# A change to a kernel

A Trainium2 kernel in raw Bass. Each change is traced through the code before it is run; then its result is given, and at the end why.

## The inputs

From the reference program:

~~~python
D_MODEL = 1024
BATCH = 1
SEQ = 256
DEPTH = 1
CHUNK = 64
N_META = 16
Q_BLOCK = 128
HEAD_DIM = 64
N_HEADS_FOX = 8
N_HEADS_SB = 8
WIDTH_FOX = N_HEADS_FOX * HEAD_DIM
WIDTH_SB = N_HEADS_SB * HEAD_DIM
D_FF = 2816
CONV_WIDTH = 3
EPS = 1e-6
SPLIT_SIZES = (WIDTH_FOX, WIDTH_FOX, WIDTH_FOX, N_HEADS_FOX,
               WIDTH_SB, WIDTH_SB, WIDTH_SB, D_MODEL, D_MODEL)
PROJ_WIDTH = sum(SPLIT_SIZES)
SPLIT_POINTS = tuple(sum(SPLIT_SIZES[:i + 1]) for i in range(len(SPLIT_SIZES) - 1))
PLE_DIM = 256
N_DIFF_HEADS = 8
DIFF_HEAD_DIM = 64
DIFF_V_DIM = 2 * DIFF_HEAD_DIM
N_RET_HEADS = 4
RET_KEY_DIM = 128
RET_VAL_DIM = 2 * RET_KEY_DIM
D_FF_2 = 4 * D_MODEL
RET_CHUNK = 128
DIFF_QK_W = N_DIFF_HEADS * 2 * DIFF_HEAD_DIM
DIFF_V_W = N_DIFF_HEADS * DIFF_V_DIM
RET_QK_W = N_RET_HEADS * RET_KEY_DIM
RET_V_W = N_RET_HEADS * RET_VAL_DIM
D_IN = sum(IN_SPLITS)
_drawn_inputs = setup_inputs
def setup_inputs(seed=0):
    out = dict(first_inputs(seed))
    for name, value in second_inputs(seed + 1).items():
        if name != "x":
            out[name + "_2"] = value
    return out
def setup_inputs(seed=0):
    import zlib
    import numpy as np
    out = dict(_drawn_inputs(seed))
    spreads = {}
    factors = {'conv_b': 3.039,
     'g_mix_2': 5.298,
     'lam_q1_2': 200.0,
     'lam_k1_2': 5.993,
     'lam_q2_2': 40.84,
     'lam_k2_2': 23.877,
     'g_diff_sub_2': 190.3,
     'g_ret_sub_2': 37.996,
     'g_mlp_2': 13.837,
     'g_ple_2': 200.0,
     'w_ple_gate_2': 31.568,
     'p_2': 8.0,
     'w_ple_2': 8.0}
    for name, (base, spread) in spreads.items():
        noise = np.random.default_rng([zlib.crc32(name.encode()), seed]).standard_normal(out[name].shape)
        drawn = base * np.exp(spread * noise) if base else spread * noise
        out[name] = __import__('jax').numpy.asarray(drawn.astype(out[name].dtype))
    for name, factor in factors.items():
        out[name] = (out[name] * factor).astype(out[name].dtype)
    return out
~~~

## The kernel

This version passes the check below. Parts that the changes do not touch are left out, as marked.

~~~python
from contextlib import ExitStack
import numpy as np
import concourse.bass as bass
from concourse import mybir
P = 128
F32 = mybir.dt.float32
F32R = mybir.dt.float32r
ALU = mybir.AluOpType
ACT = mybir.ActivationFunctionType
AX = mybir.AxisListType
EXP_SET = "natural_log_exp_and_others"
SIG_SET = "sigmoid_and_others"
GELU_SET = "gelu_apprx_tanh_and_others"
NM = 16
L = 272
T0 = 14
LQ = L - T0
# ... lines 18 to 25 left out
NRAW, NHL = 4, 4
# ... lines 27 to 35 left out
def up1(j, half):
    return B_FF + 2 * j + max(0, j - LAG1) + half
def down1(d):
    return B_FF + 2 * min(d + LAG1 + 1, FF1) + d
def up2(j):
    return B_FF2 + j + max(0, j - LAG2)
def down2(d):
    return B_FF2 + min(d + LAG2 + 1, FF2) + d
N_IN, N_MIX1, N_UP1, N_IN2, N_MIX2, N_UP2, N_GATE = range(7)
Q_MIX1, Q_UP2, Q_FIN = 0, 5, 10
def hi_count(i):
    return i + 1 - hid_count(i)
def by_vector(i):
    return i in (1, 4) or i > B_VA + 3 and i % 8 == 3 and i < B_GP
def hid_count(i):
    return sum(by_vector(j) for j in range(i + 1))
N_GATES = 16
# ... lines 53 to 58 stand in the diff
DIFF_AT = [6, 10, 14, 18, 24, 28, 34, 38]
# ... lines 60 to 67 stand in the diff
C_SEL = C_MMASK + 128
NCST = C_SEL + 8
COL_G1, COL_G2, COL_G3, COL_GMIX, COL_GMLP, COL_GPLE, COL_GFIN = (8 * i for i in range(7))
COL_BF, COL_GDIFF, COL_GRET, COL_EPS = 56, 57, 58, 66
COL_CONV = 67
COL_F = COL_CONV + 4 * 2 * FF1 + 1
NCOL = COL_F + 8 * KT
X_PART = (0, 0, 1, 1, 1, 1, 1, 1)
CK = ((0, 144), (144, 416))
DK = ((0, 128), (128, 384))
def program(nc, wts, xT, cst, fcst, lamv, pT, out):
    ctx = ExitStack()
    with ctx:
        def sb(name, shape, dt=F32):
            return ctx.enter_context(nc.sbuf_tensor(name, shape, dt))
        def sem(name):
            return ctx.enter_context(nc.semaphore(name))
        raw = sb("raw", [P, NRAW, 1024])
        wh = sb("wh", [P, NHL, 1024], F32R)
        wl = sb("wl", [P, NHL, 1024], F32R)
        xc = sb("xc", [P, KT + KT * L])
        g0 = xc[:, 0:KT]
        hT = xc[:, KT:KT + KT * L].rearrange("p (k t) -> p k t", k=KT)
        xnh = sb("xnh", [P, KT, L], F32R)
        xnl = sb("xnl", [P, KT, L], F32R)
        a1h = sb("a1h", [P, KT, LQ], F32R)
        a1l = sb("a1l", [P, KT, LQ], F32R)
        a2h = sb("a2h", [P, KT, S], F32R)
        a2l = sb("a2l", [P, KT, S], F32R)
        qk = sb("qk", [P, 16, L])
        va = sb("va", [P, 12, 512])
        gt = sb("gt", [P, 16, LQ])
        gr = sb("gr", [P, KT, S])
        work = sb("work", [P, 8, 418])
        tmpb = sb("tmpb", [P, 6, L])
        rb = sb("rb", [P, 2, L])
        small = sb("small", [P, 64])
        smallh = sb("smallh", [P, 2, 64])
        ccol = sb("ccol", [P, NCOL])
        csb = sb("csb", [P, NCST])
        onesb = sb("onesb", [P, 128])
        cfh = a2h[0:104, :, :].rearrange("p a b -> p (a b)")[:, 0:L]
        selr = sb("selr", [104, 8], F32R)
# ... lines 111 to 116 stand in the diff
        kb = gr[:, 1:7, :].rearrange("p a b -> p (a b)").rearrange("p (m t) -> p m t", m=4)
        bank = [ctx.enter_context(nc.psum_tensor(f"bank{i}", [P, 512], F32)) for i in range(8)]
# ... lines 119 to 125 stand in the diff
        mmask = csb[:, C_MMASK:C_MMASK + 128]
        eps = ccol[:, COL_EPS:COL_EPS + 1]
        b8 = ccol[0:8, COL_BF:COL_BF + 1]
        nc_sb = tmpb[0:8, 5, :]
        s_raw = [sem(f"s_raw{i}") for i in range(NRAW)]
        s_x = [sem("s_x0"), sem("s_x1")]
        s_h0, s_h1, s_l0, s_l1 = sem("s_h0"), sem("s_h1"), sem("s_l0"), sem("s_l1")
        s_col, s_cst, s_lam, s_p, s_out = sem("s_col"), sem("s_cst"), sem("s_lam"), sem("s_p"), sem("s_out")
        s_init, s_pad = sem("s_init"), sem("s_pad")
        s_hi, s_hid, s_lo, s_blk = sem("s_hi"), sem("s_hid"), sem("s_lo"), sem("s_blk")
        s_sqa, s_sqd, s_sq, s_sqp = sem("s_sqa"), sem("s_sqd"), sem("s_sq"), sem("s_sqp")
        s_sum, s_ln, s_rs = sem("s_sum"), sem("s_ln"), sem("s_rs")
        s_xhi, s_xlo = sem("s_xhi"), sem("s_xlo")
        s_meta, s_vm = sem("s_meta"), sem("s_vm")
        s_rtc0 = sem("s_rtc0")
# ... lines 141 to 151 stand in the diff
        s_mt, s_an, s_hd = sem("s_mt"), sem("s_an"), sem("s_hd")
        s_rtc, s_u = sem("s_rtc"), sem("s_u")
        s_cv, s_ca, s_cb, s_gl, s_gv = (sem(f"s_{n}") for n in ("cv", "ca", "cb", "gl", "gv"))
        s_zh, s_zl, s_down = sem("s_zh"), sem("s_zl"), sem("s_down")
        s_lmd, s_lma = sem("s_lmd"), sem("s_lma")
        s_ds, s_db, s_dm, s_de, s_dn, s_dt, s_dc = (sem(f"s_{n}") for n in ("ds", "db", "dm", "de", "dn", "dt", "dc"))
        s_do, s_dx, s_dsq, s_dss, s_dv, s_dl = (sem(f"s_{n}") for n in ("do", "dx", "dsq", "dss", "dv", "dl"))
        s_dp, s_dr, s_dw, s_dh, s_ya = (sem(f"s_{n}") for n in ("dp", "dr", "dw", "dh", "ya"))
        s_rz, s_rp, s_ro, s_ry, s_rq, s_rss, s_rln, s_rrs, s_rn = (
            sem(f"s_{n}") for n in ("rz", "rp", "ro", "ry", "rq", "rss", "rln", "rrs", "rn"))
        s_rqa, s_pt = sem("s_rqa"), sem("s_pt")
        s_sg, s_sm, s_sh, s_yr = sem("s_sg"), sem("s_sm"), sem("s_sh"), sem("s_yr")
        s_x2, s_ph, s_pl, s_pp, s_rl, s_zq, s_x3 = (sem(f"s_{n}") for n in ("xm2", "ph", "pl", "pp", "rl", "zq", "x3"))
        s_gq, s_gg, s_gm, s_xf, s_y, s_yd, s_sqf, s_yt = (sem(f"s_{n}") for n in ("gq", "gg", "gm", "xf", "y", "yd", "sqf", "yt"))
        s_oa, s_od = sem("s_oa"), sem("s_od")
        def ev1(t):
# ... lines 168 to 173 left out
        xk = lambda k: hT[:, k, NM:L]
        pp = lambda k: gt[:, k, 0:S]
        GATE2 = lambda m: gt[:, 8 + m, 0:S] if m < 8 else va[:, m // 2, (m % 2) * 256:(m % 2) * 256 + 256]
        QR = lambda h: va[:, 8 + h // 2, (h % 2) * 256:(h % 2) * 256 + 256]
        KR = lambda h: va[:, 10 + h // 2, (h % 2) * 256:(h % 2) * 256 + 256]
        B_S, B_T, B_O = (3, 4), (5, 6), 7
        B_Z = lambda h: 3 + h % 4
        SB_A = lambda h: work[:, 2 * (h % 4), 0:418]
        SB_E = lambda h: work[:, 2 * (h % 4) + 1, 0:418]
# ... lines 183 to 187 left out
        p_in = va[:, 0, :].rearrange("p (k t) -> p k t", k=2)
# ... lines 189 to 191 left out
        r_ret = lambda h: work[:, 4 * (h % 2) + 1, 0:S]
        MIX_BANK = (0, 1, 2, 3, 4, 5, 6, 4)
        r_tok = small[:, 58:60]
        r_tok0 = smallh[:, 0, 16:22]
        R_AT = ((0, 128), (128, 128), (NM, 128), (NM + 128, 128), (S, NM), (0, NM))
        GATE_BANK, B_GS = (1, 3, 4, 5, 7, 4, 5, 7), 6
        YT = lambda b, half: bank[2 * b + half]
        r_fin = small[:, 56:58]
        def tensor_engine(e):
            def mm(o, lhsT, rhs, start, stop):
                return e.matmul(o, lhsT, rhs, start=start, stop=stop, skip_group_check=True)
# ... lines 203 to 267 left out
                        if kk:
                            t.then_inc(s_blk, 1)
                        if pump:
                            pump(2 * q + kk)
            e.wait_ge(s_init, 1)
            warm(10, 6)
            def input_sum(n):
                if n == 6:
                    e.wait_ge(s_sq, 3)
                    mm(bank[7][:, 0:L], ones, qk[:, 0, :], True, True).then_inc(s_sum, 1)
            values(B_VB, (1, 2), (0, 128), 0, meta=0, m0=128, pump=input_sum)
            values(B_VA, (4, 5), (NM, NM + 128), 0, meta=3)
            def sb_scores(pair):
                h0 = 2 * pair
                e.wait_ge(*ev1(1 + 2 * pair))
                e.wait_ge(*ev1(2 + 2 * pair))
# ... lines 284 to 290 stand in the diff
                    for h in (h0, h0 + 1):
                        rows = slice(64 * (h % 2), 64 * (h % 2) + 64)
                        t = mm(bank[B_Z(h)][:, a:b], kb[rows, pair, 128 * c:128 * c + 128], qk[rows, pair, q0:LQ], c == 0, False)
# ... lines 294 to 307 stand in the diff
                if pair:
                    e.wait_ge(s_olo, pair)
                for c, (q0, a, b) in enumerate(SB_CK):
                    for h in (2 * pair, 2 * pair + 1):
                        lo = 64 * (h % 2)
                        t = mm(o[lo:lo + 64, q0:LQ], va[:, c, h * 64:h * 64 + 64], SB_E(h)[:, a:b], c == 0, c == 2)
                        if c == 2:
                            t.then_inc(s_av, 1)
# ... lines 316 to 330 stand in the diff
                    selh = csb[0:8, C_SEL + h:C_SEL + h + 1]
                    t = mm(o, selh.to_broadcast([8, 2]), nc_sb[:, 0:NM], False, True)
                t.then_inc(s_mb, 1)
            def meta_turn():
                w = work[0:2, 3, 0:128]
                e.wait_ge(s_md, 7)
                for h in range(8):
                    t = mm(bank[B_T[0]][0:NM, 2 * h:2 * h + 2], w[:, h * NM:(h + 1) * NM], ident[0:2, 0:2], h == 0, h == 7)
                t.then_inc(s_mtr, 1)
            def fox_scores(pair):
                heads = (2 * pair, 2 * pair + 1)
                if pair == 0:
                    e.wait_ge(s_md, 2)
                    e.wait_ge(s_selr, 1)
                else:
                    e.wait_ge(s_fx0, 2 * pair)
                for a, b, q0, q1, n in ((0, 144, 2, 130, 144), (144, 416, 130, LQ, L)):
                    for h in heads:
                        rows = slice(64 * (h % 2), 64 * (h % 2) + 64)
                        mm(bank[B_S[h % 2]][:, a:b], qk[rows, 8 + pair, q0:q1], qk[rows, 12 + pair, 0:n], a == 0, False)
                for a, b, n in ((0, 144, 144), (144, 416, L)):
                    for h in heads:
                        rows = slice(64 * (h % 2), 64 * (h % 2) + 40)
                        t = mm(bank[B_S[h % 2]][:, a:b], selr[rows, h:h + 1].to_broadcast([40, 128]), cfh[rows, 0:n],
                               False, n == L)
                        if n == L:
                            t.then_inc(s_fb, 1)
            def fox_turn(h):
                par = h % 2
                s, tb, px = bank[B_S[par]], bank[B_T[par]], work[:, 4 * par, :]
                e.wait_ge(s_fn, 3 * h + 3)
                if h < 2:
                    e.wait_ge(s_md, 8)
                else:
                    e.wait_ge(s_fx1, h - 1)
                e.transpose(tb[:, 0:128], px[:, NM:144], ident)
                e.transpose(tb[:, 128:256], px[:, 144 + NM:144 + 144], ident)
                e.transpose(tb[:, 256:384], px[:, 144 + 144:416], ident).then_inc(s_ft, 1)
                e.transpose(s[:, 0:128], px[:, 0:128], ident)
                e.transpose(s[:, 128:256], px[:, 144:144 + 128], ident).then_inc(s_ft, 1)
            def fox_av(pair):
# ... lines 372 to 388 stand in the diff
                for h in range(0, 8, 2):
                    j = p - SB_AT[h]
                    if j == 0:
                        sb_scores(h // 2)
# ... lines 393 to 404 stand in the diff
                    j = p - FOX_AT[h]
                    if j == 0:
                        fox_scores(h // 2)
                    elif j == 4:
                        fox_turn(h)
                        fox_turn(h + 1)
                    elif j == 5:
                        fox_av(h // 2)
            def forget_products():
                e.wait_ge(s_va, 2)
                e.wait_ge(s_fgl, 1)
                for k in range(KT):
                    mm(bank[0][:, 0:L], fg[:, k, :], xnh[:, k, :], k == 0, False)
                    t = mm(bank[0][:, 0:L], fg[:, k, :], xnl[:, k, :], False, k == KT - 1)
                t.then_inc(s_fgp, 1)
            forget_products()
            for t in range(1, 33):
# ... lines 422 to 426 left out
                elif t == 3:
                    e.wait_ge(s_fd, 1)
# ... lines 429 to 434 left out
            for m in range(8):
# ... lines 436 to 440 left out
                elif m == 1:
                    e.wait_ge(*ev1(32))
                    e.wait_ge(s_fx0, 8)
# ... lines 444 to 495 left out
            def down(i, first, last, zi):
                s = i % NHL
                e.wait_ge(s_lo, i + 1)
                for m in range(8):
# ... lines 500 to 502 left out
                    t = mm(FD(m), l, a2h[:, zi, :], False, last)
                    if m == 7:
                        t.then_inc(s_blk, 1)
                    elif last and m % 2:
                        t.then_inc(s_down, 1)
            for j in range(FF1 + LAG1):
                if 0 < j < FF1:
                    for half in range(2):
                        if (j, half) == (1, 0):
                            continue
                        if j >= 2:
                            e.wait_ge(s_u, 2 * (j - 2) + half + 1)
                        tile(up1(j, half), bank[(2 * j + half) % 4][:, 0:LQ], A1H, A1L, range(KT)).then_inc(s_blk, 1)
# ... lines 516 to 554 left out
            def diff_turn(h):
                ee = work[:, 4 * (h % 2), 0:384]
# ... lines 557 to 563 left out
            def diff_av(h):
                par = h % 2
                o, at = bank[B_O2[par]], work[:, 4 * par + 3, 0:384]
                vh = lambda c: va[:, 2 * (h // 4) + c, (h % 4) * 128:(h % 4) * 128 + 128]
# ... lines 568 to 587 left out
            def ret_av(h):
                par = h % 2
                o, p = bank[B_O2[par]], work[:, 4 * par, 0:384]
# ... lines 591 to 596 left out
                for j in range(2):
                    v = lambda c, j=j: va[:, 4 + 2 * (h // 2) + c, (h % 2) * 256 + j * 128:(h % 2) * 256 + (j + 1) * 128]
# ... lines 599 to 736 left out
        def scalar_engine(e):
# ... lines 738 to 773 left out
            e.activation(selr[:, :], csb[0:104, C_SEL:C_SEL + 8], ACT.Copy).then_inc(s_selr, 1)
            e.activation(negr[:, :], negu, ACT.Copy).then_inc(s_negr, 1)
            e.wait_ge(s_pad, 5)
            e.activation(fg[:, :, 0:8], fcol, ACT.Copy).then_inc(s_fgh, 1)
            def forget():
                w0 = work[0:8, 3, 0:L]
                e.wait_ge(s_fd, 1)
                e.activation(w0, work[0:8, 7, 0:L], ACT.Abs, bias=b8).then_inc(s_fa, 1)
# ... lines 782 to 785 left out
            def sb_softplus(h):
                a = SB_A(h)
                e.wait_ge(s_z, h + 1)
                if h >= 4:
                    e.wait_ge(s_cum, h - 3)
                e.activation(a, bank[B_Z(h)][:, 0:418], ACT.Abs).then_inc(s_ab, 1)
                e.wait_ge(s_ab, h + 1)
                e.activation(a, a, ACT.Exp, scale=-1.0).then_inc(s_ex, 1)
            def sb_log(h):
                a = SB_A(h)
                e.wait_ge(s_ex, h + 1)
                e.activation(a, a, ACT.Ln, bias=1.0).then_inc(s_lg, 1)
            def sb_hi(h):
                e.wait_ge(s_mk, 3 * h + 3)
                if h >= 2:
                    e.wait_ge(s_cum, h - 1)
                e.activation(SB_AH(h), SB_A(h), ACT.Copy).then_inc(s_ahi, 1)
            def sb_exp(h):
                e.wait_ge(s_cum, h + 1)
                if h in (1, 3):
                    e.wait_ge(s_fd, 3 if h == 1 else 4)
                if h >= 4:
                    e.wait_ge(s_av, h - 3)
                e.activation(SB_E(h), bank[B_Z(h)][:, 0:418], ACT.Exp).then_inc(s_e, 1)
            def heads_hi(n, j):
                e.wait_ge(s_av, 2 * n + 2)
                e.activation(a1h[:, j, :], bank[B_O][:, 0:LQ], ACT.Copy).then_inc(s_ohi, 1)
            def meta_exp():
                w = work[0:2, 3, 0:128]
                e.wait_ge(s_md, 4)
                e.activation(w, w, ACT.Exp).then_inc(s_me, 1)
            def fox_exp(h):
                par = h % 2
                px = work[:, 4 * par, :]
                nb, sm = (small[:, 32 + 8 * par + 2 * i:34 + 8 * par + 2 * i] for i in (1, 2))
# ... lines 821 to 824 left out
            def fox_copy(h):
                par = h % 2
                e.wait_ge(s_ft, 2 * h + 1)
                if h >= 2:
                    e.wait_ge(s_av, 8 + h - 1)
                e.activation(work[:, 4 * par + 2, 0:384], bank[B_T[par]][:, 0:384], ACT.Copy).then_inc(s_fx1, 1)
            def sigmoids(ms, w):
                for m in ms:
                    e.wait_ge(*ev1(17 + m))
                    e.activation(gt[:, m, 0:w], gt[:, m, 0:w], ACT.Sigmoid).then_inc(s_gs, 1)
            def pump1(p):
                for h in range(8):
                    j = p - SB_AT[h]
                    if j == 0:
                        sb_softplus(h)
                    elif j == 1:
                        sb_log(h)
                    elif j == 4:
# ... lines 843 to 849 stand in the diff
                for h in range(8):
                    j = p - FOX_AT[h]
                    if j == 2:
                        fox_exp(h)
                    elif j == 4:
                        fox_copy(h)
                    elif j == 6 and h % 2:
                        heads_hi(4 + h // 2, h // 2)
                if p == SIG_AT - 1:
                    e.preload_act_table_set(SIG_SET)
                if p >= SIG_AT:
                    m = 2 * (p - SIG_AT)
                    sigmoids(range(m, m + 2), LQ)
            for t in range(33):
                hi_to(B_TILE + t + 4)
# ... lines 865 to 924 left out
            for j in range(FF1 + LAG1):
                if j < FF1:
                    for half in range(2):
                        i = up1(j, half)
                        if j:
                            hi_to({(2, 0): B_FF + 10, (3, 0): B_FF + 12}.get((j, half), i + 4))
                        c = COL_CONV + 4 * (half * FF1 + j)
                        slot = (2 * j + half) % 6
                        e.wait_ge(s_u, 2 * j + half + 1)
                        if j >= 3:
                            e.wait_ge(s_zl if half else s_gv, j - 2)
                        e.activation(tmpb[:, slot, 0:S], work[:, (2 * j + half) % 8, 2:2 + S], ACT.Identity,
                                     bias=ccol[:, c + 3:c + 4], scale=ccol[:, c + 2:c + 3]).then_inc(s_cv, 1)
                        if (j, half) == (0, 0):
                            e.preload_act_table_set(GELU_SET)
                        if half == 0 and j:
                            z_hi(j, (j - 1) % 4, tmpb[:, (2 * j - 1) % 6, 0:S], s_gv, down1(j - 5) if j >= 5 else None)
                        if (j, half) == (1, 0):
# ... lines 943 to 963 left out
            residual_hi(1, NM, L, COL_GMIX, a2h)
# ... lines 965 to 970 left out
            for j in range(2):
                e.wait_ge(s_lmd, j + 1)
                e.activation(small[:, 51 + j:52 + j], small[:, 49 + j:50 + j], ACT.Exp).then_inc(s_lma, 1)
            def diff_slope(h):
# ... lines 975 to 977 left out
                e.activation(work[:, 4 * (h % 2) + 2, 0:384], dist, ACT.Copy, scale=2.0 ** (-(h + 1))).then_inc(s_db, 1)
            def diff_exp(h):
# ... lines 980 to 982 left out
                for c in range(2):
                    ee = work[:, 4 * par + c, 0:384]
# ... lines 985 to 987 left out
            def diff_copy(h):
# ... lines 989 to 991 left out
                e.activation(work[:, 4 * (h % 2) + 3, 0:384], bank[B_T2][:, 0:384], ACT.Copy).then_inc(s_dc, 1)
# ... lines 993 to 1139 left out
            for b in range(2):
                e.activation(va[:, 2 * b, :], YT(b, 0)[:, :], ACT.Identity, scale=r_fin[:, b:b + 1]).then_inc(s_oa, 1)
        def vector_engine(e):
            made = {"n": 0}
            def lo_to(n):
                for i in range(made["n"], min(n, N_BLOCKS)):
                    hi, lo, src = wh[:, i % NHL, :], wl[:, i % NHL, :], raw[:, i % NRAW, :]
# ... lines 1147 to 1154 left out
                    e.tensor_tensor(lo, src, hi.bitcast(F32), ALU.subtract).then_inc(s_lo, 1)
                made["n"] = max(made["n"], n)
            def low(lo, src, hi):
                return e.tensor_tensor(lo, src, hi.bitcast(F32), ALU.subtract)
            def weighed_lo(inst, k, lo, hi, src, gcol, cols=ccol):
                e.wait_ge(s_xhi, 8 * inst + k + 1)
                e.scalar_tensor_tensor(lo, src, cols[:, gcol + k:gcol + k + 1], hi.bitcast(F32), ALU.mult,
# ... lines 1162 to 1186 left out
            made["n"] = 2
            e.wait_ge(s_raw[1], 16)
            half_hi(1, 0, s_h1)
            half_lo(1, 0, s_h1, s_l1)
            half_hi(1, 512, s_hid)
            half_lo(1, 512, s_hid, s_lo)
            for k in range(2, KT):
                input_lo(k)
                if k % 2:
                    lo_to((k + 1) // 2)
                    for i in (1, 3) if k == 3 else (k,):
                        e.tensor_tensor(qk[:, i, :], hT[:, i, :], hT[:, i, :], ALU.mult).then_inc(s_sqd, 1)
            lo_to(4)
            e.wait_ge(s_sqa, 4)
            e.wait_ge(s_sqd, 4)
            square_tree(0, 8, L, 0)
# ... lines 1203 to 1209 stand in the diff
                for c, b in enumerate(banks):
                    e.tensor_scalar(dst(1 + c), bank[b][:, :], r[:, c:c + 1], None, ALU.mult).then_inc(s_va, 1)
                e.wait_ge(s_va, n + 2)
                e.tensor_scalar(d, d, r_meta[0:NM, :], None, ALU.mult).then_inc(s_vm, 1)
            for q in range(4):
                lo_to(B_VB + q + 4)
            e.wait_ge(s_cst, 16)
            e.wait_ge(s_rs, 1)
            for c, (t0, w) in enumerate(R_AT):
                e.tensor_tensor_reduce(tmpb[0:w, c, 0:w], rb[0:w, 0, t0:t0 + w], ident[0:w, 0:w], 1.0, 0.0, ALU.mult, ALU.add,
                                       r_tok0[0:w, c:c + 1]).then_inc(s_rtc0, 1)
            e.wait_ge(s_rtc0, 6)
            values_out(B_VB, 0, lambda c: va[:, (2, 0, 1)[c], :], 0, (1, 2), r_tok0[:, 0:2], r_tok0[:, 4:5])
            for q in range(4):
                lo_to(B_VA + q + 4)
            e.wait_ge(s_col, 16)
            e.wait_ge(s_fgh, 1)
            low(fg[:, :, 32:40], fcol, fg[:, :, 0:8]).then_inc(s_fgl, 1)
            values_out(B_VA, 4, lambda c: va[:, 3 + c, :], 3, (4, 5), r_tok0[:, 2:4], r_tok0[:, 5:6])
            def forget():
                w1 = work[0:8, 7, 0:L]
# ... lines 1231 to 1235 left out
                e.tensor_tensor(w1, w1, rb[0:8, 0, 0:L], ALU.mult).then_inc(s_fd, 1)
            def forget_sums():
                w0, w1 = work[0:8, 3, 0:L], work[0:8, 7, 0:L]
                e.wait_ge(s_fa, 1)
                e.wait_ge(s_fd, 1)
                e.tensor_scalar(w1, w1, b8, 0.0, ALU.add, ALU.min).then_inc(s_fd, 1)
                e.wait_ge(s_fa, 3)
                e.wait_ge(s_fd, 2)
                e.tensor_tensor(w1, w0, w1, ALU.subtract).then_inc(s_fd, 1)
                e.wait_ge(s_fd, 3)
                e.tensor_tensor_scan(nc_sb, onesb[0:8, 0:1].to_broadcast([8, L]), w1, 0.0, ALU.mult, ALU.add).then_inc(s_fd, 1)
            def forget_halves():
                e.wait_ge(s_pad, 4)
                e.wait_ge(s_fd, 4)
                for r in (0, 64):
                    e.tensor_copy(cfh[r:r + 8, :], nc_sb).then_inc(s_fd, 1)
                e.wait_ge(s_fd, 6)
                for r in (32, 96):
                    low(cfh[r:r + 8, :], nc_sb, cfh[0:8, :]).then_inc(s_fd, 1)
            def sb_softplus(h):
                a = SB_A(h)
                e.wait_ge(s_lg, h + 1)
                e.scalar_tensor_tensor(a, bank[B_Z(h)][:, 0:418], 0.0, a, ALU.max, ALU.add).then_inc(s_sp, 1)
            def sb_lo(h):
                e.wait_ge(s_ahi, h + 1)
                if h >= 2:
                    e.wait_ge(s_cum, h - 1)
                low(SB_AL(h), SB_A(h), SB_AH(h)).then_inc(s_alo, 1)
            def heads_lo(n, j):
# ... lines 1265 to 1270 stand in the diff
                bc = lambda a: a.unsqueeze(2).to_broadcast([2, 8, NM])
                e.wait_ge(s_mb, 1)
                for par in range(2):
                    dst = w.rearrange("p (q c k) -> p q c k", c=2, k=NM)[:, :, par, :]
                    src = bank[B_S[par]][0:2, 0:64].rearrange("p (q k) -> p q k", k=NM)
                    msk = mmask[0:2, 0:64].rearrange("p (q k) -> p q k", k=NM)
                    e.tensor_tensor(dst, src, msk, ALU.add).then_inc(s_md, 1)
                e.wait_ge(s_md, 2)
                e.tensor_reduce(mx, w3, AX.X, ALU.max).then_inc(s_md, 1)
                e.wait_ge(s_md, 3)
                e.tensor_tensor(w3, w3, bc(mx), ALU.subtract).then_inc(s_md, 1)
                e.wait_ge(s_me, 1)
                e.tensor_reduce(sm, w3, AX.X, ALU.add).then_inc(s_md, 1)
                e.wait_ge(s_md, 5)
                e.reciprocal(sm, sm).then_inc(s_md, 1)
                e.wait_ge(s_md, 6)
                e.tensor_tensor(w3, w3, bc(sm), ALU.mult).then_inc(s_md, 1)
            def meta_copy():
                e.wait_ge(s_mtr, 1)
                e.tensor_copy(small[0:NM, 16:32], bank[B_T[0]][0:NM, 0:16]).then_inc(s_md, 1)
            def fox_max(h):
                par = h % 2
                s, px = bank[B_S[par]], work[:, 4 * par, :]
                mx, nb = (small[:, 32 + 8 * par + 2 * i:34 + 8 * par + 2 * i] for i in range(2))
                e.wait_ge(s_fb, h + 1)
                if h >= 2:
                    e.wait_ge(s_ft, 2 * (h - 2) + 2)
                for c, (a, b) in enumerate(CK):
                    e.tensor_tensor_reduce(px[:, a:b], s[:, a:b], fmask[:, a:b], 1.0, NEG, ALU.add, ALU.max,
                                           mx[:, c:c + 1]).then_inc(s_fm, 1)
                e.wait_ge(s_fm, 3 * h + 2)
                e.tensor_scalar(nb, mx, -1.0, None, ALU.mult).then_inc(s_fm, 1)
            def fox_scale(h):
                par = h % 2
                px, sm = work[:, 4 * par, :], small[:, 32 + 8 * par + 4:34 + 8 * par + 4]
                e.wait_ge(s_fe, 2 * h + 2)
                e.reciprocal(sm, sm).then_inc(s_fn, 1)
                e.wait_ge(s_fn, 3 * h + 1)
                for c, (a, b) in enumerate(CK):
                    e.tensor_scalar(px[:, a:b], px[:, a:b], sm[:, c:c + 1], None, ALU.mult).then_inc(s_fn, 1)
            def fox_copy(h):
                par = h % 2
# ... lines 1313 to 1319 stand in the diff
                    if j == 2:
# ... lines 1321 to 1327 stand in the diff
                elif p == META_AT + 3:
                    meta_copy()
                for h in range(8):
                    j = p - FOX_AT[h]
                    if j == 1:
                        fox_max(h)
                    elif j == 2:
                        fox_scale(h)
                    elif j == 4:
                        fox_copy(h)
                    elif j == 6 and h % 2:
                        heads_lo(4 + h // 2, h // 2)
            for t in range(33):
                lo_to(B_TILE + t + 4)
                pump1(2 * t)
# ... lines 1343 to 1374 left out
            def mix_lo(inst, m, hi, lo):
                e.wait_ge(s_xhi, 8 * inst + m + 1)
                low(lo[:, m, :], tmpb[:, 2 * m % 6, 0:lo.shape[-1]], hi[:, m, :]).then_inc(s_xlo, 1)
# ... lines 1378 to 1398 left out
            def add_normed(n, src, gcol, r, root, n0, n1, inst, gnext, hi, lo, between):
# ... lines 1400 to 1407 left out
                for k in range(KT + 1):
# ... lines 1409 to 1413 left out
                    if k:
                        weighed_lo(inst, k - 1, lo[:, k - 1, 0:n1 - n0], hi[:, k - 1, 0:n1 - n0], h(k - 1), gnext)
# ... lines 1416 to 1424 left out
            def up_out(n):
# ... lines 1426 to 1431 left out
                e.tensor_tensor(work[:, n % 8, 0:LQ], bank[n % 4][:, 0:LQ], rb[:, 0, 0:LQ], ALU.mult).then_inc(s_u, 1)
                lo_to({1: B_FF + 6, 3: B_FF + 8, 4: B_FF + 9, 5: B_FF + 10, 6: B_FF + 11, 7: B_FF + 12}.get(n, i + 4))
            up_out(0)
            for j in range(FF1 + LAG1):
                if j < FF1:
                    for half in range(2):
                        n = 2 * j + half
                        c = COL_CONV + 4 * (half * FF1 + j)
                        x, u = tmpb[:, n % 6, 0:S], work[:, n % 8, 0:LQ]
# ... lines 1441 to 1444 left out
                        if half == 0 and j > 1:
# ... lines 1446 to 1469 left out
            add_normed(1, FD, COL_G3, rb[:, 1, 0:S], 4, NM, L, N_IN2, COL_GMIX, a2h, a2l, {3: B_V2 + 3, 6: B_V2 + 4})
# ... lines 1471 to 1487 left out
            values2_out(B_V2, lambda c: va[:, c, :], (3, 4), s_va, r_tok)
            lo_to(B_V2 + 11)
            values2_out(B_V2 + 4, lambda c: va[:, 2 + c, :], (6, 7), s_va, r_tok)
            lam, gdiff = small[:, 48:49], small[:, 53:54]
            e.wait_ge(s_lam, 16)
            for j in range(2):
                e.tensor_tensor_reduce(lamb[:, 2 * j, :], lamb[:, 2 * j, :], lamb[:, 2 * j + 1, :], 1.0, 0.0, ALU.mult, ALU.add,
                                       small[:, 49 + j:50 + j]).then_inc(s_lmd, 1)
            e.wait_ge(s_lma, 2)
            e.tensor_tensor(lam, small[:, 51:52], small[:, 52:53], ALU.subtract).then_inc(s_lmd, 1)
# ... lines 1498 to 1500 left out
            def diff_max(h):
                par = h % 2
                bias = work[:, 4 * par + 2, 0:384]
# ... lines 1504 to 1508 left out
                for c in range(2):
                    e.wait_ge(s_ds, 2 * h + c + 1)
                    for j, (a, b) in enumerate(DK):
                        e.tensor_tensor_reduce(work[:, 4 * par + c, a:b], bank[B_S2[c]][:, a:b], bias[:, a:b], 1.0, NEG,
# ... lines 1513 to 1515 left out
            def diff_combine(h):
                par = h % 2
                sm = smallh[:, par, 8:12]
                e0, e1 = work[:, 4 * par, 0:384], work[:, 4 * par + 1, 0:384]
# ... lines 1520 to 1552 left out
            def ret_decay(h):
# ... lines 1554 to 1560 left out
                e.tensor_tensor(work[:, 4 * par, 0:384], bank[B_S2[par]][:, 0:384], decay[:, h, :], ALU.mult).then_inc(s_rp, 1)
# ... lines 1562 to 1641 left out
            for r in range(2):
# ... lines 1643 to 1646 left out
                values2_out(B_VR + 4 * r, lambda c: va[:, 4 + 2 * r + c, :], VR_BANK[r], s_evD, r_tok)
# ... lines 1648 to 1716 left out
                gate_root(m)
                if m in (0, 2):
                    lo_to(B_GP + (7 if m == 0 else 8))
                for n in {2: (0,), 3: (1,), 4: (2, 3), 5: (4,), 6: (5, 6), 7: (7,)}.get(m, ()):
                    gate_add(n)
            e.wait_ge(s_xf, 8)
            e.wait_ge(s_sqp, Q_FIN + 3)
            e.tensor_tensor(qk[:, 4, 0:S], xk(7), xk(7), ALU.mult).then_inc(s_sqf, 1)
            e.tensor_scalar(gr[:, 7, :], xk(7), ccol[:, COL_GFIN + 7:COL_GFIN + 8], None, ALU.mult).then_inc(s_yd, 1)
            e.wait_ge(s_rs, 8)
            e.wait_ge(s_yt, 8)
            for b in range(2):
                e.tensor_scalar(va[:, 2 * b + 1, :], YT(b, 1)[:, :], r_fin[:, b:b + 1], None, ALU.mult).then_inc(s_od, 1)
        def gpsimd_engine(e):
            e.memset(a1h[:, :, 128:256].bitcast(F32), 0.0).then_inc(s_pad, 1)
            e.memset(kb[:, :, L:384], 0.0).then_inc(s_pad, 1)
# ... lines 1733 to 1738 stand in the diff
                e.wait_ge(s_xhi, k + 1)
                e.tensor_copy(a1h[:, k, 128:128 + NM], xnh[:, k, S:L]).then_inc(s_meta, 1)
                e.wait_ge(s_xlo, k + 1)
                e.tensor_copy(a1h[:, k, 192:192 + NM], xnl[:, k, S:L]).then_inc(s_meta, 1)
                e.tensor_copy(a1h[:, k, 0:NM], xnh[:, k, 0:NM]).then_inc(s_meta, 1)
                e.tensor_copy(a1h[:, k, 64:64 + NM], xnl[:, k, 0:NM]).then_inc(s_meta, 1)
            def keep(buf, base, n):
                return e.affine_select(out=buf, in_=buf, compare_op=ALU.is_gt, fill=0.0, base=base, pattern=[[1, n]],
                                       channel_multiplier=-1)
            def keep_causal(buf, done):
                keep(buf[:, 0:114], T0, 114).then_inc(done, 1)
                keep(buf[:, 258:386], 0, 128).then_inc(done, 1)
                keep(buf[:, 402:418], 0, 16).then_inc(done, 1)
            for p in range(66):
                for h in range(8):
                    j = p - SB_AT[h]
                    if j == 2:
                        e.wait_ge(s_sp, h + 1)
                        keep_causal(SB_A(h), s_mk)
# ... lines 1758 to 1763 stand in the diff
                    e.wait_ge(s_m1, base + 2 * m + 2)
                    e.tensor_tensor(x1, x1, x2, ALU.add).then_inc(s_m3, 1)
            def square_add(q0, acc, buf, n, cols, sq0):
                for m in range(1, n + 1):
                    e.wait_ge(s_sqa, sq0 + m + 1)
                    if m > 1:
                        e.wait_ge(s_sqp, q0 + m - 1)
                    e.tensor_tensor(qk[:, acc, 0:cols], qk[:, acc, 0:cols], qk[:, buf(m), 0:cols], ALU.add).then_inc(s_sqp, 1)
            mix_add(0, LQ)
            square_add(Q_MIX1, 8, lambda m: 9 + m % 4, 5, LQ, 4)
            for p in range(112):
                for h in range(8):
                    if p == DIFF_AT[h] + DIFF_AV[h] + 6:
                        v2 = qk[:, 8 + h, 0:S]
                        e.wait_ge(s_dl, 2 * h + 2)
                        e.tensor_tensor(v2, tmpb[:, h % 6, 0:S], v2, ALU.add).then_inc(s_dp, 1)
# ... lines 1780 to 1782 left out
        def sync_engine(e):
# ... lines 1784 to 1797 left out
            e.dma_start(csb[:, :], cst).then_inc(s_cst, 16)
            e.dma_start(lamb[:, :, :], lamv).then_inc(s_lam, 16)
            for i in range(NRAW, N_BLOCKS):
                if i == B_WO + 6:
                    e.wait_ge(s_av, 16)
                    e.dma_start(p_in, pT.rearrange("k p t -> p k t")).then_inc(s_p, 16)
                load(i)
            for b in range(2):
                e.wait_ge(s_oa, b + 1)
                e.wait_ge(s_od, b + 1)
                e.dma_start(out[b], va[:, 2 * b:2 * b + 2, :].rearrange("p a b -> p (a b)")).then_inc(s_out, 16)
            e.wait_ge(s_out, 32)
        sync_engine(nc.sync)
        scalar_engine(nc.scalar)
        vector_engine(nc.vector)
        gpsimd_engine(nc.gpsimd)
        tensor_engine(nc.tensor)
def constants():
    c = np.zeros((P, NCST), np.float32)
# ... lines 1817 to 1823 stand in the diff
    for q0, a, n in ((0, 0, 128), (128, 128, 256)):
        d = (q0 + i[:, None]) - np.arange(n)[None, :]
        c[:, C_DIST + a:C_DIST + a + n] = np.where(d >= 0, -d, NEG)
    log_gamma = np.log(1.0 - 2.0 ** (-5.0 - np.arange(4)))
    for h in range(4):
        for m0, a, n0, n in ((0, 0, 0, 256), (128, 256, 128, 128)):
            rel = (n0 + np.arange(n)[None, :]) - (m0 + i[:, None])
            c[:, C_DECAY + h * 384 + a:C_DECAY + h * 384 + a + n] = np.where(rel >= 0, np.exp(log_gamma[h] * np.maximum(rel, 0)), 0.0)
    c[0:2, C_MMASK:C_MMASK + 128] = np.tile(np.where(np.arange(NM)[None, :] <= T0 + np.arange(2)[:, None], 0.0, NEG), (1, 8))
    for r in range(0, P, 32):
        c[r:r + 8, C_SEL:C_SEL + 8] = np.eye(8)
    return c
def kernel(**inputs):
    import concourse.bacc as _bacc
    from concourse.bass_utils import run_bass_kernel_spmd as _run
# ... lines 1839 to 1905 left out
~~~

## The check

Each version is built for the chip and then run in the instruction-level simulator with its race detector on. The run must end, and the outputs must be finite and agree with the reference within bounds. A version can fail by a data race, a semaphore race, a deadlock, NaN or inf, wrong values, a read of memory that it has not written, or a refusal by the build. The simulator fills memory that was never written with NaN and refuses most reads of bytes that still belong to an earlier tile.

## Change 1, to the kernel above

~~~diff
--- before.py
+++ after.py
@@ -53,6 +53,7 @@
 EV1 = "-" + "D" * 32
 EV2 = "D" * 52
 SB_AT = [6 + 5 * (h // 2) for h in range(8)]
+SB_AV = [10, 10, 10, 10, 10, 10, 13, 13]
 META_AT = 34
 FOX_AT = [37 + 5 * (h // 2) for h in range(8)]
 SIG_AT = 60
@@ -60,8 +61,8 @@
 DIFF_AV = [7, 7, 9, 9, 9, 9, 9, 9]
 RET_AT = [64, 64, 66, 66]
 SILU_AT = [81 + 3 * m for m in range(8)]
-C_IDENT, C_NEGU, C_NEG1 = 0, 128, 256
-C_FMASK = 384
+C_IDENT, C_NEGU = 0, 128
+C_FMASK = 256
 C_DIST = C_FMASK + 416
 C_DECAY = C_DIST + 384
 C_MMASK = C_DECAY + 4 * 384
@@ -111,6 +112,7 @@
         fg = a2l[:, 0:4, :].rearrange("p a (b c) -> p (a b) c", b=2)
         fcol = ccol[:, COL_F:COL_F + 8 * KT].rearrange("p (k c) -> p k c", k=KT)
         negr = sb("negr", [P, 128], F32R)
+        neg1r = sb("neg1r", [P, 128], F32R)
         SB_AH = lambda h: a1h[:, 0:4, :].rearrange("p a b -> p (a b)")[:, 418 * (h % 2):418 * (h % 2) + 418]
         SB_AL = lambda h: a1l[:, 0:4, :].rearrange("p a b -> p (a b)")[:, 418 * (h % 2):418 * (h % 2) + 418]
         lamb = gr[:, 0, :].rearrange("p (a b) -> p a b", a=4)
@@ -119,7 +121,6 @@
         ident = csb[:, C_IDENT:C_IDENT + 128]
         ones = onesb[:, :]
         negu = csb[:, C_NEGU:C_NEGU + 128]
-        negone = csb[:, C_NEG1:C_NEG1 + 128]
         fmask = csb[:, C_FMASK:C_FMASK + 416]
         dist = csb[:, C_DIST:C_DIST + 384]
         decay = csb[:, C_DECAY:C_DECAY + 4 * 384].rearrange("p (h n) -> p h n", h=4)
@@ -141,11 +142,12 @@
         s_va, s_evA, s_evD = sem("s_va"), sem("s_evA"), sem("s_evD")
         s_fgh, s_fgl, s_fgp, s_fgs = sem("s_fgh"), sem("s_fgl"), sem("s_fgp"), sem("s_fgs")
         s_fa, s_fd, s_selr = sem("s_fa"), sem("s_fd"), sem("s_selr")
-        s_mq, s_mb, s_mtr, s_md, s_me = sem("s_mq"), sem("s_mb"), sem("s_mtr"), sem("s_md"), sem("s_me")
+        s_mb, s_mtr, s_md, s_me = sem("s_mb"), sem("s_mtr"), sem("s_md"), sem("s_me")
         s_z, s_ab, s_ex, s_lg, s_sp, s_mk = (sem(f"s_{n}") for n in ("z", "ab", "ex", "lg", "sp", "mk"))
         s_cum, s_e, s_emk, s_av, s_ohi, s_olo = (sem(f"s_{n}") for n in ("cum", "e", "emk", "av", "ohi", "olo"))
         s_fb, s_fm, s_fe, s_fn = (sem(f"s_{n}") for n in ("fb", "fm", "fe", "fn"))
         s_ft, s_fx1, s_fx0 = sem("s_ft"), sem("s_fx1"), sem("s_fx0")
+        s_fz, s_fq = sem("s_fz"), sem("s_fq")
         s_gs = sem("s_gs")
         s_negr, s_ahi, s_alo = sem("s_negr"), sem("s_ahi"), sem("s_alo")
         s_m1, s_m3, s_m3d = sem("s_m1"), sem("s_m3"), sem("s_m3d")
@@ -284,7 +286,7 @@
                 if pair == 0:
                     e.wait_ge(s_va, 8)
                     e.wait_ge(s_vm, 2)
-                    e.wait_ge(s_pad, 3)
+                    e.wait_ge(s_pad, 7)
                 elif pair >= 2:
                     e.wait_ge(s_e, h0 - 2)
                 for c, (q0, a, b) in enumerate(SB_CK):
@@ -294,14 +296,15 @@
                         if c == 2:
                             t.then_inc(s_z, 1)
             def sb_cumsum(h):
-                z, a = bank[B_Z(h)], SB_A(h)
+                z = bank[B_Z(h)]
                 e.wait_ge(s_negr, 1)
                 e.wait_ge(s_alo, h + 1)
-                mm(z[:, 0:418], negr[:, :], SB_AH(h), False, False)
-                mm(z[:, 0:418], negr[:, :], SB_AL(h), False, False)
-                mm(z[:, 114:258], negone, a[:, 258:402], False, False)
-                mm(z[:, 114:402].rearrange("p (r c) -> p r c", r=2)[:, :, 128:144], negone,
-                   a[:, 402:418].unsqueeze(1).to_broadcast([P, 2, 16]), False, True).then_inc(s_cum, 1)
+                for half, last in ((SB_AH(h), False), (SB_AL(h), True)):
+                    mm(z[:, 0:418], negr[:, :], half, False, False)
+                    mm(z[:, 114:258], neg1r[:, :], half[:, 258:402], False, False)
+                    t = mm(z[:, 114:402].rearrange("p (r c) -> p r c", r=2)[:, :, 128:144], neg1r[:, :],
+                           half[:, 402:418].unsqueeze(1).to_broadcast([P, 2, 16]), False, last)
+                t.then_inc(s_cum, 1)
             def sb_av(pair):
                 o = bank[B_O]
                 e.wait_ge(s_emk, 6 * pair + 6)
@@ -316,15 +319,12 @@
             def meta_scores():
                 e.wait_ge(*ev1(16))
                 e.wait_ge(s_e, 8)
+                e.wait_ge(s_fd, 8)
                 for h in range(8):
                     par, pair = h % 2, h // 2
                     o = bank[B_S[par]][0:2, pair * NM:(pair + 1) * NM]
-                    t = mm(o, qk[64 * par:64 * par + 64, 8 + pair, 0:2], qk[64 * par:64 * par + 64, 12 + pair, 0:NM],
-                           pair == 0, False)
-                t.then_inc(s_mq, 1)
-            def meta_bias():
-                e.wait_ge(s_fd, 8)
-                e.wait_ge(s_mq, 1)
+                    mm(o, qk[64 * par:64 * par + 64, 8 + pair, 0:2], qk[64 * par:64 * par + 64, 12 + pair, 0:NM],
+                       pair == 0, False)
                 for h in range(8):
                     par, pair = h % 2, h // 2
                     o = bank[B_S[par]][0:2, pair * NM:(pair + 1) * NM]
@@ -372,17 +372,16 @@
                 o = bank[B_O]
                 e.wait_ge(s_fx1, 2 * pair + 2)
                 e.wait_ge(s_fx0, 2 * pair + 2)
+                e.wait_ge(s_fq, 2 * pair + 2)
                 e.wait_ge(s_olo, 4 + pair)
-                for c, rows, q0, q1 in ((0, NM, 0, 2), (0, NM, 2, LQ), (1, P, 2, LQ), (2, P, 130, LQ)):
+                for c, q0 in ((0, 0), (1, 2), (2, 130)):
                     for h in (2 * pair, 2 * pair + 1):
                         lo, par = 64 * (h % 2), h % 2
-                        if q1 == 2:
-                            p = small[0:NM, 16 + 2 * h:18 + 2 * h]
-                        elif c == 0:
-                            p = work[0:NM, 4 * par + 3, 0:256]
+                        if c == 0:
+                            p = work[:, 4 * par + 3, 0:LQ]
                         else:
                             p = work[:, 4 * par + 2, 256 * c - 256:128 * c + 128]
-                        t = mm(o[lo:lo + 64, q0:q1], va[0:rows, 3 + c, h * 64:h * 64 + 64], p, q1 == 2, c == 2)
+                        t = mm(o[lo:lo + 64, q0:LQ], va[:, 3 + c, h * 64:h * 64 + 64], p, c == 0, c == 2)
                         if c == 2:
                             t.then_inc(s_av, 1)
             def pump1(p):
@@ -393,12 +392,10 @@
                     elif j == 6:
                         sb_cumsum(h)
                         sb_cumsum(h + 1)
-                    elif j == 8:
+                    elif j == SB_AV[h]:
                         sb_av(h // 2)
                 if p == META_AT:
                     meta_scores()
-                elif p == META_AT + 1:
-                    meta_bias()
                 elif p == META_AT + 3:
                     meta_turn()
                 for h in range(0, 8, 2):
@@ -843,7 +840,7 @@
                         sb_hi(h)
                     elif j == 6:
                         sb_exp(h)
-                    elif j == 9 and h % 2:
+                    elif j == SB_AV[h] + 1 and h % 2:
                         heads_hi(h // 2, 4 + h // 2)
                 if p == META_AT + 1:
                     meta_exp()
@@ -1203,7 +1200,7 @@
             def values_out(i0, n, dst, meta, banks, r, r_meta):
                 e.wait_ge(s_blk, i0 + 4)
                 d, o = dst(0)[0:NM, :], bank[meta]
-                e.wait_ge(s_pad, 3)
+                e.wait_ge(s_pad, 6)
                 e.tensor_copy(d, o[64:64 + NM, :]).then_inc(s_va, 1)
                 e.wait_ge(s_va, n + 1)
                 e.tensor_tensor(d, d, o[0:NM, :], ALU.add).then_inc(s_va, 1)
@@ -1265,6 +1262,7 @@
                 e.wait_ge(s_ohi, n + 1)
                 low(a1l[:, j, :], bank[B_O][:, 0:LQ], a1h[:, j, :]).then_inc(s_olo, 1)
             def meta_softmax():
+                e.wait_ge(s_fz, 1)
                 w = work[0:2, 3, 0:128]
                 w3 = w.rearrange("p (h k) -> p h k", k=NM)
                 mx, sm = small[0:2, 0:8], small[0:2, 8:16]
@@ -1313,7 +1311,9 @@
                 e.wait_ge(s_ft, 2 * h + 2)
                 if h >= 2:
                     e.wait_ge(s_av, 8 + h - 1)
-                e.tensor_copy(work[0:NM, 4 * par + 3, 0:256], bank[B_S[par]][0:NM, 0:256]).then_inc(s_fx0, 1)
+                if h < 2:
+                    e.wait_ge(s_fz, h + 1)
+                e.tensor_copy(work[0:NM, 4 * par + 3, 2:LQ], bank[B_S[par]][0:NM, 0:256]).then_inc(s_fx0, 1)
             def pump1(p):
                 for h in range(8):
                     j = p - SB_AT[h]
@@ -1321,7 +1321,7 @@
                         sb_softplus(h)
                     elif j == 3:
                         sb_lo(h)
-                    elif j == 9 and h % 2:
+                    elif j == SB_AV[h] + 1 and h % 2:
                         heads_lo(h // 2, 4 + h // 2)
                 if p == META_AT + 1:
                     meta_softmax()
@@ -1733,6 +1733,8 @@
             e.memset(va[:, 2, :], 0.0).then_inc(s_pad, 1)
             e.memset(cfh.bitcast(F32), 0.0).then_inc(s_pad, 1)
             e.memset(a2l[:, 0:4, :].bitcast(F32), 0.0).then_inc(s_pad, 1)
+            e.memset(va[:, 3, :], 0.0).then_inc(s_pad, 1)
+            e.memset(neg1r[:, :].bitcast(F32), -1.0).then_inc(s_pad, 1)
             e.wait_ge(s_init, 2)
             e.wait_ge(s_pad, 1)
             for k in range(KT):
@@ -1758,6 +1760,20 @@
                     elif j == 5:
                         e.wait_ge(s_e, h + 1)
                         keep_causal(SB_E(h), s_emk)
+            def fox_clear(par):
+                e.wait_ge(s_av, 6 + 2 * par)
+                e.memset(work[:, 4 * par + 3, 0:LQ], 0.0).then_inc(s_fz, 1)
+            def fox_meta(h):
+                par = h % 2
+                e.wait_ge(s_md, 8)
+                e.wait_ge(s_fz, 2)
+                if h >= 2:
+                    e.wait_ge(s_av, 8 + h - 1)
+                e.tensor_copy(work[0:NM, 4 * par + 3, 0:2], small[0:NM, 16 + 2 * h:18 + 2 * h]).then_inc(s_fq, 1)
+            fox_clear(0)
+            fox_clear(1)
+            for h in range(8):
+                fox_meta(h)
             def mix_add(base, n):
                 for m in range(7):
                     x1, x2 = tmpb[:, 2 * m % 6, 0:n], tmpb[:, (2 * m + 1) % 6, 0:n]
@@ -1817,7 +1833,6 @@
     i = np.arange(P)
     c[:, C_IDENT:C_IDENT + P] = np.eye(P)
     c[:, C_NEGU:C_NEGU + P] = np.where(i[:, None] >= i[None, :], -1.0, 0.0)
-    c[:, C_NEG1:C_NEG1 + P] = -1.0
     q1, q2 = NM + i[:, None], NM + P + i[:, None]
     c[:, C_FMASK:C_FMASK + 144] = np.where(np.arange(144)[None, :] <= q1, 0.0, NEG)
     c[:, C_FMASK + 144:C_FMASK + 416] = np.where(np.arange(L)[None, :] <= q2, 0.0, NEG)
~~~

### Trace

1. Hunks in order.
 - `SB_AV` is added.
 - `C_NEG1` goes, so `C_FMASK` is 256.
 - `neg1r` [128,128] F32R is added and `negone` removed.
 - `s_mq` is removed; `s_fz` and `s_fq` are added.
 - `sb_scores(0)` waits for `s_pad` 7.
 - `sb_cumsum` uses six F32R products instead of two F32R pairs plus F32 ones.
 - `meta_bias` is folded into `meta_scores`.
 - `fox_av` has three chunks of full rows.
 - PE `sb_av` and the scalar/vector heads steps move to `SB_AV`.
 - `values_out` waits for `s_pad` 6.
 - `meta_softmax` waits for `s_fz` 1.
 - Vector `fox_copy` writes columns 2:LQ.
 - GpSimd gains two memsets, `fox_clear` and `fox_meta`.
 - The host drops one constant block.

2. Constants and space. `csb` loses 128 columns (512 bytes) and `neg1r` adds 512 bytes, so the sum does not move. Host and device both derive later offsets from `C_FMASK`, and `C_SEL` and `NCST` follow. Semaphores grow by one, and the printed names stay under the 256 on the core, of which some are reserved.

3. Who writes `neg1r` before it is read? `e.memset(neg1r[:, :].bitcast(F32), -1.0)` is the seventh `s_pad` increment. PE waits for 7 in `sb_scores(0)` at p=6, before `sb_cumsum(0)` at p=12. All seven increments come from GpSimd, so 7 means every memset is done. The value -1.0 survives any shortening of the mantissa. A memset through a bitcast into an F32R operand already feeds matmuls in `fg`, so the form is accepted by this builder.

4. Cumsum arithmetic. The old code took `a[:, 258:402]` and `a[:, 402:418]` times -1. The new code does the same for the high half and then the low half, whose sum is A to within the rounding of the low half. Output ranges match: 114:258 takes 144 columns from 144. The strided view takes [P,2,16], with rows starting at 242 and 386, from a [P,2,16] broadcast. Offsets inside the halves, 258, 402 and 418 more for odd heads, are even. Are the halves masked? `sb_hi` waits for `s_mk` 3h+3, and `sb_lo` follows `s_ahi`; yes. `t.then_inc(s_cum, 1)` sits on the last product of the low half, so `sb_hi(h)`'s wait for `s_cum` h-1 still protects the alternating halves. All six products use start False onto scores already in the bank.

5. PE no longer reads SB_A. Once it is masked, its remaining readers are scalar `sb_hi` and vector `sb_lo`. `sb_softplus(4)` overwrites slot 0 after `s_cum` 1, which PE gives only after `s_alo` 1. The reuse is closed.

6. The later `sb_av`, by p. `SB_AT` is 6, 11, 16, 21 per pair, so av falls at 16, 21, 26, 34 and heads at 17, 22, 27, 35. Can anything wait for an av that PE reaches only after needing that waiter?
 - At p=16 PE runs `sb_av(0)` (`s_emk` 6, from exponentials at 12), then `sb_scores(2)` with `s_e` 2.
 - `sb_exp(4)` on scalar at 22 needs `s_av` 1, given at 16.
 - `sb_exp(6)` at 27 needs `s_av` 3, given at 21.
 - PE's av at 21 needs `s_olo` 1 (vector p=17), at 26 needs 2 (22), and at 34 needs 3 (27).
 - GpSimd at its p=26 waits for `s_e` 7 and 8, with no need of anything later.
 
 No cycle among these. The odd-head tests `j == SB_AV[h] + 1` give 11 and 14, colliding with no earlier branch.

7. `meta_scores` at p=34 now waits for `s_fd` 8 before its first product. Forget increments are 1, then 2 to 4, 6 and 8. The call place of `forget_halves` on vector is left out. Vector's `meta_softmax` at 35 waits for `s_mb`, so the halves stand before it in the passing order. Whether they sit behind a tile needing PE past p=34 cannot be seen; `sb_exp(3)` at p=17 already needs `s_fd` 4, so an early call is likely. Removing `s_mq` loses only a PE wait on PE. The Trainium skill's TensorE page says matmuls start and complete in program order, so the bias products add after the scores. The first product per bank clears the bits, and the other pairs overwrite disjoint columns.

8. `fox_clear`. `work` 3 is SB_E(1) and SB_E(5); `work` 7 is SB_E(3) and SB_E(7). `e.wait_ge(s_av, 6 + 2 * par)` gives 6 for slot 3 (pair 2 complete) and 8 for slot 7 (pair 3 complete). Those also lie after the exp writes and GpSimd's own masks through `s_emk`. The forget rows in these slots were needed before `sb_exp(1)` and `sb_exp(3)`.

9. Does the clear erase meta weights? Vector writes `work[0:2, 3, 0:128]` only after `s_fz` 1. GpSimd reaches `fox_clear(0)` after its p loop, whose last real work is at p=26, and needs only PE p=26. No cycle with vector p=35. The meta weights then leave dirty values in rows 0 and 1. `fox_copy(0)` covers rows 0:16, columns 2:258, and `fox_meta(0)` covers columns 0:2, so nothing stale stays.

10. Are those overwrites early for `meta_turn`'s read of w? `fox_meta` waits for `s_md` 8, which follows `s_mtr`. Vector `fox_copy(0)` waits for `s_ft` 2, behind `meta_turn` on PE. The source `small[0:NM, 16:32]` is written by `meta_copy` before `s_md` 8, and GpSimd reads partitions 0 to 15 of SBUF only. Its two columns are disjoint from vector's 2:LQ, so those two writers need no order.

11. Head reuse. `fox_meta(2)` and `fox_copy(2)` wait for `s_av` 9, which is head 0's final chunk; head 3 waits for 10; head 7 waits for 14. Head 7's slot was read by head 5, whose increment is 14. Rows 16:128 remain zero, as no printed fox step writes them: they use slots 4par, 4par+2, and rows 0:16 of 4par+3.

12. `fox_av(0)` at p=42 waits for `s_fx0` 2 and `s_fq` 2; `fox_meta(0)` itself waited for `s_fz` 2, so both clears are visible. Widths: c=0 gives 258 columns, c=1 gives work 0:256 into 2:258, c=2 gives 256:384 into 130:258. The start product now covers the whole output. The two heads are at partitions 0 and 64, separate quadrants. Columns 0:2 get meta weights only, as before.

13. `va[:, 3]` rows 16:128 must be finite, since 0 times NaN spoils the sum. The memset is `s_pad` 6, and `values_out` waits for 6 before writing rows 0:16. PE's `s_pad` 7 covers its own read. The scalar wait for 5 still names the `a2l` memset, whose position did not move.

14. GpSimd afterwards enters `mix_add`. The last `fox_meta` needs `s_av` 14, given by PE at p=52 (pair 2's fox av). Pair 3 at p=57 then waits for `s_fq` 8, which GpSimd can give. No mix work is due before that.

15. Weighing. No certain fault was met. The riskiest new access is the full-row read of `work[:, 4 * par + 3, 0:LQ]`, closed by `e.wait_ge(s_fq, 2 * pair + 2)` with `e.wait_ge(s_fz, 2)` behind it. The residual doubt is the unseen place of `forget_halves`, where a deadlock could arise. The forecast is a pass.

Verdict before the run: it passes the check (chance of passing: 85 in 100).

### Result

The version passed the check. It also gave the right result on a Trainium2 chip.

## Why change 1 passed

A near version deadlocked:

~~~text
DeadlockException: Deadlock detected!
simulate(): machine quiescent with 65 timeline(s) still parked — deadlock:
  core 0 I-2627: parked on SemWait { wait: SyncWait { sync_type: semaphore, id: 120, ant_name: Some("s_blk"), wait_mode: sem_ge_imm, wait_value: Some(11), wait_reg: None }, receive_overhead_ns: 7 }
  core 0 I-5002: parked on SemWait { wait: SyncWait { sync_type: semaphore, id: 151, ant_name: Some("s_sp"), wait_mode: sem_ge_imm, wait_value: Some(1), wait_reg: None }, receive_overhead_ns: 35 }
[cut]
~~~

From that version to this one:

~~~diff
--- before.py
+++ after.py
@@ -287,5 +287,5 @@
                     e.wait_ge(s_va, 8)
                     e.wait_ge(s_vm, 2)
-                    e.wait_ge(s_pad, 6)
+                    e.wait_ge(s_pad, 7)
                 elif pair >= 2:
                     e.wait_ge(s_e, h0 - 2)
@@ -1201,5 +1201,5 @@
                 e.wait_ge(s_blk, i0 + 4)
                 d, o = dst(0)[0:NM, :], bank[meta]
-                e.wait_ge(s_pad, 5)
+                e.wait_ge(s_pad, 6)
                 e.tensor_copy(d, o[64:64 + NM, :]).then_inc(s_va, 1)
                 e.wait_ge(s_va, n + 1)
@@ -1734,4 +1734,6 @@
             e.memset(cfh.bitcast(F32), 0.0).then_inc(s_pad, 1)
             e.memset(a2l[:, 0:4, :].bitcast(F32), 0.0).then_inc(s_pad, 1)
+            e.memset(va[:, 3, :], 0.0).then_inc(s_pad, 1)
+            e.memset(neg1r[:, :].bitcast(F32), -1.0).then_inc(s_pad, 1)
             e.wait_ge(s_init, 2)
             e.wait_ge(s_pad, 1)
~~~

The change is right because PE's and Vector's waits on `s_pad` match what GpSimd now posts. GpSimd does seven memsets, each with `.then_inc(s_pad, 1)`. The sixth clears `va[:, 3, :]` and the seventh fills `neg1r`. `values_out` waits for 6 before it writes rows 0:16 of `va[:, 3]`. `sb_scores(0)` waits for 7 before PE reaches `sb_cumsum(0)`, the first reader of `neg1r`, and later the full-row read of `va[:, 3]` in `fox_av`.

The near version lacked both memsets, so `s_pad` stopped at 5. `values_out` asked for 5 and was served, but `e.wait_ge(s_pad, 6)` in `sb_scores(0)` could never be met. PE halts there. The message fits this: I-5002 waits for `s_sp` 1, likely GpSimd before `keep_causal` of head 0, whose scores were never made. I-2627 waits for `s_blk` 11, likely Vector's wait for a tile that PE never finished. PE's own wait is not among the lines shown.

The deciding rule comes from the code: no wait may exceed the sum of the increments that can reach it. Had the waits been low enough to pass, `neg1r` and rows 16 to 127 of `va[:, 3]` would have had no printed writer before PE reads them; not run.

The overwrite of the meta weights is ordered as well: `fox_meta` waits for `s_md` 8, and vector `fox_copy(0)` for `s_ft` 2.

The trace in hindsight. The forecast was right. Steps 3 and 13 decided it: they counted seven increments and matched the waits for 7 and 6 to them. Step 1 is false in "two F32R pairs plus F32 ones": the old code had two F32R products and two F32 products. Step 9 is false in "needs only PE p=26": GpSimd's wait for `s_e` 8 needs `sb_exp(7)`, which needs `s_cum` 8 from PE at p=27. That is still before p=34, so its conclusion stands. Step 6 has the same slip in "with no need of anything later": GpSimd's p=26 needs `sb_exp(6)` and `sb_exp(7)`, which Scalar issues at p=27; they wait on nothing that needs GpSimd's p=26, so no cycle arises. Step 7 guessed at the unseen call of `forget_halves`, and step 14's "No mix work is due before that" rested on left-out lines. The run settles both for deadlock.

To carry over. When a change adds or drops increments of a counting semaphore together with new buffers to initialise, recount all its increments against every wait on it, and check that each wait covers the initialisation its reader needs.
